# A change to a kernel

A Trainium2 kernel in raw Bass. Each change is traced through the code before it is run; then its result is given, and at the end why.

## The inputs

From the reference program:

~~~python
D_MODEL = 1024
BATCH = 1
SEQ = 128
DEPTH = 4
DEC_BATCH = 1
DEC_SEQ = 256
PAST_LEN = 128
GRID_W = 64
N_MIXERS = 3
N_ATTN_LAYERS = (DEPTH + 2) // 3
N_CONV_LAYERS = (DEPTH + 1) // 3
N_HGRN_LAYERS = DEPTH // 3
N_MOD = 9
N_NORMS = 6
D_FF = 2816
FFN_RES = 0.5
ATTN_HEADS = 16
ATTN_KV_HEADS = 4
ATTN_GROUPS = ATTN_HEADS // ATTN_KV_HEADS
HEAD_DIM = 64
ATTN_DIM = ATTN_HEADS * HEAD_DIM
WINDOW = 128
BLOCK = 128
ATTN_SCALE = HEAD_DIM ** -0.5
ROPE_BASE = 10000.0
ROPE_PAIRS_PER_AXIS = HEAD_DIM // 4
CONV_WIDTH = 3
HGRN_HEADS = 8
HGRN_DK = 128
HGRN_DV = D_MODEL // HGRN_HEADS
HGRN_FD = HGRN_HEADS * HGRN_DK
CHUNK = 16
EPS = 1e-6
kernel_name = 'hybrid_diffusion_prefix_trunk_step'
_drawn_inputs = setup_inputs
def setup_inputs(seed: int = 0) -> dict:
    key = jax.random.key(seed)
    ks = jax.random.split(key, 24)
    nrm = lambda k, shape, s: jax.random.normal(k, shape, jnp.float32) * s
    D = D_MODEL
    qkv_dim = ATTN_DIM + 2 * ATTN_KV_HEADS * HEAD_DIM
    return {
        'x_prompt': nrm(ks[0], (BATCH, SEQ, D), 1.0),
        'x_sample': nrm(ks[1], (DEC_BATCH, DEC_SEQ, D), 1.0),
        'cache_k': nrm(ks[2], (DEC_BATCH, N_ATTN_LAYERS, PAST_LEN, ATTN_KV_HEADS, HEAD_DIM), 1.0),
        'cache_v': nrm(ks[3], (DEC_BATCH, N_ATTN_LAYERS, PAST_LEN, ATTN_KV_HEADS, HEAD_DIM), 1.0),
        'state_hgrn': nrm(ks[4], (DEC_BATCH, N_HGRN_LAYERS, 2, HGRN_HEADS, HGRN_DK, HGRN_DV), 0.5),
        'c': nrm(ks[5], (DEC_BATCH, D), 1.0),
        'c_ctx': nrm(ks[6], (D,), 1.0),
        'w_ada': nrm(ks[7], (DEPTH, D, N_MOD * D), 0.5 * D ** -0.5),
        'b_ada': nrm(ks[8], (DEPTH, N_MOD * D), 0.01),
        'norm_g': 1.0 + nrm(ks[9], (DEPTH, N_NORMS, D), 0.05),
        'w_ffn_in': nrm(ks[10], (DEPTH, 2, D, 2 * D_FF), D ** -0.5),
        'w_ffn_out': nrm(ks[11], (DEPTH, 2, D_FF, D), D_FF ** -0.5),
        'w_attn_qkv': nrm(ks[12], (N_ATTN_LAYERS, D, qkv_dim), D ** -0.5),
        'w_attn_o': nrm(ks[13], (N_ATTN_LAYERS, ATTN_DIM, D), ATTN_DIM ** -0.5),
        'attn_sink': nrm(ks[14], (N_ATTN_LAYERS, ATTN_HEADS), 1.0),
        'w_conv_in': nrm(ks[15], (N_CONV_LAYERS, D, 3 * D), D ** -0.5),
        'conv_w': nrm(ks[16], (N_CONV_LAYERS, CONV_WIDTH, D), CONV_WIDTH ** -0.5),
        'conv_b': nrm(ks[17], (N_CONV_LAYERS, D), 0.01),
        'w_conv_out': nrm(ks[18], (N_CONV_LAYERS, D, D), D ** -0.5),
        'w_hgrn_in': nrm(ks[19], (N_HGRN_LAYERS, D, 3 * HGRN_FD + 2 * D), D ** -0.5),
        'hgrn_lb': nrm(ks[20], (2, DEPTH, HGRN_FD), 1.0),
        'hgrn_norm_g': 1.0 + nrm(ks[21], (N_HGRN_LAYERS, HGRN_DV), 0.05),
        'w_hgrn_out': nrm(ks[22], (N_HGRN_LAYERS, D, D), D ** -0.5),
    }
def setup_inputs(seed=0):
    import zlib
    import numpy as np
    out = dict(_drawn_inputs(seed))
    spreads = {}
    factors = {'state_hgrn': 8.0, 'attn_sink': 8.0, 'conv_b': 22.205, 'hgrn_norm_g': 17.066}
    for name, (base, spread) in spreads.items():
        noise = np.random.default_rng([zlib.crc32(name.encode()), seed]).standard_normal(out[name].shape)
        drawn = base * np.exp(spread * noise) if base else spread * noise
        out[name] = jnp.asarray(drawn.astype(out[name].dtype))
    for name, factor in factors.items():
        out[name] = (out[name] * factor).astype(out[name].dtype)
    return out
~~~

## The kernel

This version passes the check below. Parts that the changes do not touch are left out, as marked.

~~~python
from contextlib import ExitStack
import numpy as np
import concourse.bass as bass
from concourse import mybir
F32 = mybir.dt.float32
F32R = mybir.dt.float32r
I32 = mybir.dt.int32
ALU = mybir.AluOpType
ACT = mybir.ActivationFunctionType
AX_X = mybir.AxisListType.X
P = 128
D = 1024
DC = D // P
TP, TS = 128, 256
T = TP + TS
# ... lines 16 to 20 left out
HEADS, KVH, HD = 16, 4, 64
EPS = 1e-6
GROUPS = ((0, TP), (TP, T))
# ... lines 24 to 80 left out
def build(nc, ins, outs, n_sub=12):
# ... lines 82 to 103 left out
    QKV_CHUNKS = [DC, DC + 1, 0, DC + 2, DC + 3] + list(range(1, DC))
# ... lines 105 to 114 left out
    def mixer_blocks(s):
        if sub_kind[s] == "attn":
            w_in, w_out = W["w_attn_qkv"][s // 9], W["w_attn_o"][s // 9]
            mine = [Phase(s, "qkv", 3, lambda i, j: col_block(w_in, QKV_CHUNKS[4 * i + j] * P))]
        elif sub_kind[s] == "conv":
# ... lines 120 to 175 left out
    def mod_cols(u):
        return slice(u * DC, (u + 1) * DC)
# ... lines 178 to 247 left out
    psum = [psum_stack.enter_context(nc.psum_tensor(f"bank{n}", [P, 512], F32)) for n in range(8)]
    sem_stack = ExitStack()
    def sem(name):
        return sem_stack.enter_context(nc.semaphore(name))
    raw_landed = [sem(f"raw_landed{n}") for n in range(RAW)]
    w_hi_made, w_lo_made, block_done = sem("w_hi_made"), sem("w_lo_made"), sem("block_done")
    bank_free = [sem(f"bank_free{n}") for n in range(4)]
    a_read, b_read, h2_hi_made, h2_lo_made = sem("a_read"), sem("b_read"), sem("h2_hi_made"), sem("h2_lo_made")
    ada_landed = [sem(f"ada_landed{n}") for n in range(DC // 2)]
    ada_first_in = [sem(f"ada_first_in{n}") for n in range(2 * DC)]
    fold_made, sums_made = sem("fold_made"), sem("sums_made")
    ada_used, rows_copied, rows_made = sem("ada_used"), sem("rows_copied"), sem("rows_made")
    ada_turned, mods_made = sem("ada_turned"), sem("mods_made")
    s_ready, g_ready, cols_step = sem("s_ready"), sem("g_ready"), sem("cols_step")
    g_written, g_landed = sem("g_written"), sem("g_landed")
    acc_done, squares_made, og_made, o_var_made, o_r_made = (
        sem("acc_done"), sem("squares_made"), sem("og_made"), sem("o_var_made"), sem("o_r_made"))
    h_lo_last, y_made, y_var_made, y_r_made, hn_made, hn_turned = (
        sem("h_lo_last"), sem("y_made"), sem("y_var_made"), sem("y_r_made"), sem("hn_made"), sem("hn_turned"))
    hf_low, hf_high = sem("hf_low"), sem("hf_high")
    h_low_made, h_high_made, h_lo_made = sem("h_low_made"), sem("h_high_made"), sem("h_lo_made")
    consts_in, consts_set = sem("consts_in"), sem("consts_set")
    vec_in, x_in = sem("vec_in"), sem("x_in")
    turn_done, turn_copied_v, turn_copied_a = sem("turn_done"), sem("turn_copied_v"), sem("turn_copied_a")
    cond_made = sem("cond_made")
    out_stored = sem("out_stored")
    def stores_until(s):
        return 2 * sub_kind[:s].count("attn")
    def need(eng, signal, n):
        if n > 0:
            eng.wait_ge(signal, n)
# ... lines 279 to 285 left out
    mix_hi_made, o_lo_made = sem("mix_hi_made"), sem("o_lo_made")
# ... lines 287 to 292 left out
    SCALE = HD ** -0.5
# ... lines 294 to 296 left out
    vt = put("vt", [P, NT, KVH * HD])
    pt2 = put("pt2", [P, KEYS])
    kc = put("kc", [P, KVH, P])
    vc = put("vc", [P, KVH * HD])
# ... lines 301 to 304 left out
    kc_raw = put("kc_raw", [P, KVH, 2, HD])
# ... lines 306 to 312 left out
    k_new = put("k_new", [P, KVH * HD])
    soft = put("soft", [P, 2, 16])
    rope_tmp = put("rope_tmp", [P, 2, TS])
    rot_m = attn_k[:, 0:P]
    dup_m = [attn_k[:, P * (1 + g):P * (2 + g)] for g in range(2)]
    duprot_m = [attn_k[:, P * (3 + g):P * (4 + g)] for g in range(2)]
    cos_t = attn_k[:, 5 * P:5 * P + TS]
    sin_t = attn_k[:, 5 * P + TS:5 * P + 2 * TS]
# ... lines 321 to 326 stand in the diff
    prob_made, soft_step, p_normed, pt_done = sem("prob_made"), sem("soft_step"), sem("p_normed"), sem("pt_done")
    pt_copied_v, pt_copied_a, pv_done = sem("pt_copied_v"), sem("pt_copied_a"), sem("pv_done")
    qkv_taken = sem("qkv_taken")
    def attn_number(s):
        return s // 9
    put = pool_of(span)
    conv_z = put("conv_z", [P, DC, T])
    conv_r = put("conv_r", [P, DC, T])
    conv_step = sem("conv_step")
# ... lines 336 to 365 left out
    def level_cols(lv):
        return slice(NT * 32 * (1 + lv % 2), NT * 32 * (2 + lv % 2))
    def evacuated(eng, s, p):
        bank = hgrn_bank(p)
# ... lines 370 to 373 left out
    def per_slot(name):
        return [sem(f"{name}{z}") for z in range(2)]
    mask_in, lb_step, sig_made = sem("mask_in"), sem("lb_step"), sem("sig_made")
# ... lines 377 to 390 left out
    def sp_core_start(sp, s):
# ... lines 392 to 400 left out
        elif sub_kind[s] == "hgrn":
            sp_hgrn_start(sp, s)
    def sp_core(sp, s):
# ... lines 404 to 408 left out
        elif sub_kind[s] == "hgrn":
            sp_hgrn_core(sp, s)
    def pe_core(pe, s):
        for x in range(4):
            pe.wait_ge(bank_free[x], use_end[s][x] + 1)
    ROPE_ORDER = [("k", 0), ("k", 1), ("q", 0), ("k", 2), ("k", 3)] + [("q", j) for j in range(1, DC)]
    FIRST_ROPES = 5
    Q_AT = {j: ROPE_ORDER.index(("q", j)) for j in range(DC)}
    def qkv_bank(p):
# ... lines 418 to 423 stand in the diff
    def pe_attn(pe, s, first_two, in_block, out_part):
        mm = nc.tensor.matmul
        a, mi, b0 = attn_number(s), mixer_number(s), first_block[s]
        taken = len(QKV_CHUNKS) * a
        def turn_cache():
            pe.wait_ge(attn_in, 16 * 5 * (a + 1))
            for g in range(KVH):
# ... lines 431 to 433 left out
        def turn_values():
            pe.wait_ge(qkv_taken, taken + 5)
# ... lines 436 to 443 left out
        def dup(g):
            if g == 0:
                pe.wait_ge(qkv_taken, taken + 1)
            elif g == 1:
                pe.wait_ge(attn_turn_copied, 4 * a + 1)
            else:
                pe.wait_ge(qkv_taken, taken + 2)
                pe.wait_ge(k_dup_copied, KVH * a + g - 1)
            mm(psum[4 + (g + 1) % 2][:, 0:T], dup_m[g % 2], qkv[:, DC + g // 2, :], start=True,
# ... lines 453 to 461 stand in the diff
            stat, src = (duprot_m[i % 2], DC + i // 2) if kind == "k" else (rot_m, i)
            mm(psum[rope_bank(n)][:, 0:TS], stat, qkv[:, src, TP:T], start=True, stop=True).then_inc(rope_rot, 1)
        def scores(j):
            g = 2 * j // (HEADS // KVH)
            pe.wait_ge(rope_add, ROPE * a + Q_AT[j] + 1)
            pe.wait_ge(k_dup_copied, KVH * a + g + 1)
            if j == 0:
                pe.wait_ge(qkv_taken, taken + 5)
            else:
                pe.wait_ge(score_read, HEADS * a + 2 * j)
            halves = [slice(0, HD), slice(HD, P)]
            q = [[qkv[half, j, t * P:(t + 1) * P] for t in range(NT)] for half in halves]
            for x, half in enumerate(halves):
                mm(psum[2 * x][:, 0:TS], q[x][1], kd[half, g, TP:T], start=True, stop=True)
            for x, half in enumerate(halves):
                mm(psum[2 * x + 1][:, 0:TS], q[x][2], kd[half, g, TP:T], start=True, stop=True)
# ... lines 478 to 481 left out
            for x, half in enumerate(halves):
                mm(psum[2 * x][:, T:T + P], q[x][0], kd[half, g, 0:TP], start=True, stop=True).then_inc(score_done, 1)
# ... lines 484 to 495 left out
        def values(c):
# ... lines 497 to 499 left out
            if c == 0:
                pe.wait_ge(rope_sin, ROPE * a + FIRST_ROPES)
            else:
                pe.wait_ge(mix_hi_made, DC * mi + c)
            cols = slice(g * HD, (g + 1) * HD)
            key = [vt[:, 1, cols], vt[:, 2, cols], vc[:, cols]]
            for x in range(2):
                lo = HD * x
                mm(psum[6][lo:lo + HD, 0:P], vt[:, 0, cols], pt[(2 * c + x) % 3][:, 3 * P:4 * P], start=True,
                   stop=True, tile_position=(0, lo))
            for blk in range(2):
                for k in range(3):
                    kt = 4 * blk + k
                    for x in range(2):
                        lo = HD * x
                        last = mm(psum[6][lo:lo + HD, (1 + blk) * P:(2 + blk) * P], key[k],
# ... lines 516 to 522 left out
        pe.wait_ge(qkv_taken, taken + 1)
        rotate(0)
        rotate(1)
        in_block(b0 + 3, qkv_bank(3))
        dup(1)
        rotate(2)
        dup(2)
        rotate(3)
        pe.wait_ge(qkv_taken, taken + 1)
        in_block(b0 + 4, qkv_bank(4))
        dup(3)
# ... lines 534 to 546 stand in the diff
                turn_probs(2 * j - 1)
            scores(j + 1)
        turn_probs(HEADS - 4)
        values(DC - 3)
        turn_probs(HEADS - 3)
        pe.wait_ge(score_read, HEADS * (a + 1))
        out_part(0, range(2))
# ... lines 554 to 561 left out
    def act_attn(act, s, split):
        A = nc.scalar.activation
        a, mi, b0 = attn_number(s), mixer_number(s), first_block[s]
        def take(p):
            act.wait_ge(block_done, b0 + p + 1)
            A(qkv[:, QKV_CHUNKS[p], :], psum[qkv_bank(p)][:, 0:T], ACT.Copy).then_inc(qkv_taken, 1)
        def copy_cache():
            act.wait_ge(attn_turned, 3 * a + 1)
            A(kc[:, :, :].rearrange("p g s -> p (g s)"), psum[4][:, :], ACT.Copy).then_inc(attn_turn_copied, 1)
        def copy_values():
            act.wait_ge(attn_turned, 3 * a + 2)
            A(vt[:, 0:2, :].rearrange("p n d -> p (n d)"), psum[4][:, :], ACT.Copy).then_inc(attn_turn_copied, 1)
            act.wait_ge(attn_turned, 3 * a + 3)
            A(vt[:, 2, :], psum[5][:, 0:2 * P], ACT.Copy).then_inc(attn_turn_copied, 1)
            A(k_new[:, :], psum[5][:, 2 * P:4 * P], ACT.Copy).then_inc(attn_turn_copied, 1)
        def copy_key(g):
            act.wait_ge(k_dup_done, KVH * a + g + 1)
            A(kd[:, g, :], psum[4 + (g + 1) % 2][:, 0:T], ACT.Copy).then_inc(k_dup_copied, 1)
        def copy_probs(h):
            act.wait_ge(pt_done, HEADS * a + h + 1)
            if h >= 3:
                act.wait_ge(pv_done, DC * a + (h - 3) // 2 + 1)
# ... lines 584 to 589 stand in the diff
                act.wait_ge(pt_done, HEADS * a + h - 2)
            neg = soft[:, h % 2, 3:6]
            for g in range(3):
                seg = slice(SEG_AT[g], SEG_AT[g] + SEG[g])
                A(pr[h % 3][:, seg], sm[:, h % 2, seg], ACT.Exp, bias=neg[:, g:g + 1], scale=SCALE,
                  accum_out=soft[:, h % 2, 6 + g:7 + g])
            A(soft[:, h % 2, 9:12], neg, ACT.Exp, bias=sink[:, h:h + 1]).then_inc(prob_made, 1)
        def output(c):
            act.wait_ge(pv_done, DC * a + c + 1)
            act.wait_ge(o_lo_made, DC * mi + c - 1 + CREDIT)
            A(tmp[:, 2 + c % 2, :], psum[6][:, 0:T], ACT.Copy)
            A(o_hi[:, c, :], psum[6][:, 0:T], ACT.Copy).then_inc(mix_hi_made, 1)
# ... lines 602 to 609 left out
        take(3)
        copy_key(1)
        copy_key(2)
        split(b0 + 9)
        take(4)
        copy_key(3)
        split(b0 + 10)
# ... lines 617 to 622 stand in the diff
                copy_probs(2 * j - 2)
            probs(2 * j + 1)
            if j >= 2:
                output(j - 2)
            if j >= 1:
                copy_probs(2 * j - 1)
            split(b0 + 11 + j)
# ... lines 630 to 632 left out
        copy_probs(HEADS - 3)
        probs(HEADS - 1)
        copy_probs(HEADS - 2)
        output(DC - 2)
        copy_probs(HEADS - 1)
        output(DC - 1)
    def dve_attn(dve, s, split):
# ... lines 640 to 650 stand in the diff
            if h >= 2:
                dve.wait_ge(prob_made, n - 1)
            x = h % 2
            for g in range(3):
                seg = slice(SEG_AT[g], SEG_AT[g] + SEG[g])
                src = psum[2 * x][:, seg] if g < 2 else psum[2 * x + 1][:, 0:T]
                last = V.tensor_tensor_reduce(sm[:, x, seg], src, band_t[:, seg], 1.0, sink8[:, h:h + 1],
# ... lines 658 to 660 left out
            V.tensor_scalar(soft[:, x, 3:6], soft[:, x, 0:3], -SCALE, None, ALU.mult).then_inc(neg_made, 1)
# ... lines 662 to 666 left out
        def normalize(h):
# ... lines 668 to 673 left out
            for g in range(3):
                seg = slice(SEG_AT[g], SEG_AT[g] + SEG[g])
                last = V.tensor_scalar(pr[h % 3][:, seg], pr[h % 3][:, seg], soft[:, x, 12 + g:13 + g], None, ALU.mult)
# ... lines 677 to 679 left out
        rope(0)
        rope(1)
        split(b0 + 8)
        rope(2)
        rope(3)
        split(b0 + 9)
        rope(4)
        dve.wait_ge(sink8_made, a + 1)
        for j in range(DC - 1):
# ... lines 689 to 696 stand in the diff
        maxima(HEADS - 2)
        maxima(HEADS - 1)
        copy_probs(HEADS - 3)
        normalize(HEADS - 2)
        split(b0 + 17)
        normalize(HEADS - 1)
        copy_probs(HEADS - 1)
        dve.wait_ge(out_stored, 16 * stores_until(s + 1))
    def gp_attn(gp, s):
        G = nc.gpsimd
# ... lines 707 to 716 stand in the diff
                            ALU.subtract).then_inc(o_lo_made, 1)
        gp.wait_ge(attn_in, 16 * 5 * (a + 1))
        G.tensor_scalar(sink8[:, :], sink[:, :], 1.0 / SCALE, None, ALU.mult).then_inc(sink8_made, 1)
        for n in range(FIRST_ROPES):
            cosine(n)
# ... lines 722 to 727 stand in the diff
        A = nc.scalar.activation
        ja, jb = 2 * half, 2 * half + 1
        block = ph.block0 + 4 * i
        if ph.kind == "conv_z":
            act.wait_ge(block_done, block + ja + 1)
            act.wait_ge(bank_free[jb], ph.use0[jb] + i + 1)
            A(tmp[:, half, :], psum[ja][:, 0:T], ACT.Copy).then_inc(bank_free[ja], 1)
    def dve_mix(dve, ph, i, half):
        V = nc.vector
        ja, jb = 2 * half, 2 * half + 1
        block = ph.block0 + 4 * i
        if ph.kind == "conv_z":
            c = 2 * i + half
            dve.wait_ge(bank_free[ja], ph.use0[ja] + i + 2)
            dve.wait_ge(block_done, block + jb + 1)
            V.tensor_tensor(conv_z[:, c, :], psum[jb][:, 0:T], tmp[:, half, :], ALU.mult).then_inc(bank_free[jb], 1)
# ... lines 744 to 747 left out
            V.tensor_scalar(r, z, tap(1), misc[:, bass.ds(CB + c, 1)], ALU.mult, ALU.add).then_inc(conv_step, 1)
            n = 5 * c + 1
            for q, (j, (lo, hi)) in enumerate([(0, g) for g in GROUPS] + [(2, g) for g in GROUPS]):
                dve.wait_ge(conv_step, n + (0 if q == 0 else q - 1))
                dst, src = (slice(lo + 1, hi), slice(lo, hi - 1)) if j == 0 else (slice(lo, hi - 1), slice(lo + 1, hi))
                V.scalar_tensor_tensor(out=conv_r[:, c, dst], in0=conv_z[:, c, src], scalar=tap(j),
                                       in1=conv_r[:, c, dst], op0=ALU.mult, op1=ALU.add).then_inc(conv_step, 1)
        elif ph.kind == "conv_g":
            for j in (ja, jb):
                c = 4 * i + j
                dve.wait_ge(block_done, block + j + 1)
# ... lines 759 to 761 left out
                V.tensor_tensor(tmp[:, j, :], psum[j][:, 0:T], conv_r[:, c, :], ALU.mult).then_inc(bank_free[j], 1)
                dve.wait_ge(bank_free[j], ph.use0[j] + i + 2)
                V.tensor_copy(o_hi[:, c, :], tmp[:, j, :]).then_inc(mix_hi_made, 1)
    def gp_mix(gp, ph, i):
        G = nc.gpsimd
        if ph.kind == "conv_g":
            for j in range(4):
                c = 4 * i + j
                gp.wait_ge(mix_hi_made, DC * mixer_number(ph.s) + c + 1)
                G.tensor_tensor(o_lo[:, c, :], tmp[:, j, :], o_hi[:, c, :].bitcast(F32),
                                ALU.subtract).then_inc(o_lo_made, 1)
    def gp_core(gp, s):
        if sub_kind[s] == "hgrn":
            gp_hgrn_core(gp, s)
        elif sub_kind[s] == "attn":
            gp_attn(gp, s)
# ... lines 778 to 788 left out
    def sp_hgrn_start(sp, s):
        sp.wait_ge(block_done, phases[s][0].block0 + 1)
# ... lines 791 to 793 left out
    def sp_hgrn_state_in(sp, i):
        for z in range(2):
            need(sp, o_done[z], i)
# ... lines 797 to 810 left out
    def pe_hgrn(pe, s, first_two, in_block, out_part):
        mm = nc.tensor.matmul
        ph = phases[s][0]
        def diagonal(z, i):
            pe.wait_ge(k_init[z], 2 * i + 2)
            pe.wait_ge(q_step[z], Q_STEPS * i + 2)
            need(pe, x_copied[z], i)
            for t in range(NT):
                for g in range(4):
                    rows = slice(t * P + 32 * g, t * P + 32 * g + 32)
# ... lines 821 to 824 left out
        def turn_v(z, i):
            evacuated(pe, s, SLOTS * i + 6 + z)
            need(pe, st_copied[z], i)
# ... lines 828 to 831 left out
        def level(z, i, lv):
# ... lines 833 to 837 left out
            if lv < LOW:
# ... lines 839 to 841 left out
                need(pe, merged[z], LOW * i + lv)
# ... lines 843 to 851 left out
            need(pe, o_step[z], i)
# ... lines 853 to 906 left out
        def step(i, k):
# ... lines 908 to 910 left out
            for z in range(2):
                if k < LEVELS:
                    level(z, i, k)
                elif k == LEVELS:
                    across(z, i)
                elif k == LEVELS + 1:
                    end_state(z, i)
            for z in range(2):
                if k == 0 and i > 0:
                    norm_sums(z, i - 1)
                elif k == 2 and i > 0:
                    norm_spread(z, i - 1)
                elif k == 3:
                    turn_v(z, i)
                elif k == LEVELS + 1:
# ... lines 926 to 946 left out
        for c in range(DC - TAIL):
            out_part(c, (1, 2))
            for z in range(2):
                if c == 0:
                    norm_sums(z, last_pair)
                elif c == 1:
                    norm_spread(z, last_pair)
    def act_lower_bound(act):
        A = nc.scalar.activation
        act.wait_ge(lb_step, 2)
        A(lb_exp[:, :, :, :], lb_exp[:, :, :, :], ACT.Exp).then_inc(lb_step, 1)
    def act_hgrn(act, s, split):
        A = nc.scalar.activation
# ... lines 960 to 962 left out
        def evacuate(p):
            kind, h = hgrn_block(p)
            bank = hgrn_bank(p)
            act.wait_ge(block_done, ph.block0 + p + 1)
            if kind == "v":
                A(hg_v[:, h, :], psum[bank][:, 0:T], ACT.Copy).then_inc(bank_free[bank], 1)
# ... lines 969 to 972 left out
        def keys(z, i):
            need(act, kr_turned[z], i)
            for d in range(DIRS):
                evacuated(act, s, SLOTS * i + 2 + 2 * d + z)
                A(hg_kr[z][:, d, :], hg_f[d][:, 2 * i + z, :], ACT.Identity, bias=ones[:, 0:1],
                  scale=-1.0).then_inc(k_init[z], 1)
        def weave(z, i, lv):
            if lv == 0:
                act.wait_ge(k_init[z], 2 * i + 2)
                need(act, scr_done[z], SCORE_STEPS * (i - 1) + 1 + LOW if i > 0 else 0)
# ... lines 983 to 985 left out
            A(hg_m[z][:, :], woven(hg_kr[z], 0, T, 1 << lv), ACT.Copy).then_inc(woven_made[z], 1)
        def diagonal(z, i):
            act.wait_ge(scr_done[z], SCORE_STEPS * i + 1)
            need(act, s_copied[z], 5 * i)
            A(hg_low[z][:, :, :].rearrange("p t q -> p (t q)"), psum[SCORE + z][:, 0:NT * 32],
              ACT.Copy).then_inc(diag_copied[z], 1)
        def values(z, i):
            act.wait_ge(v_turned[z], i + 1)
            A(hg_v[:, 2 * i + z, :], psum[BYTOKEN + z][:, 0:T], ACT.Copy).then_inc(vt_copied[z], 1)
        def scores(z, i):
            sc = hg_q[:, 2 * i + z, :]
            act.wait_ge(scr_done[z], SCORE_STEPS * i + 1 + LEVELS)
            A(sc, psum[OUT + z][:, 0:T], ACT.Copy).then_inc(s_copied[z], 1)
            act.wait_ge(merged[z], LOW * (i + 1))
            act.wait_ge(s_copied[z], 5 * i + 1)
            for g in range(4):
                rows = slice(32 * g, 32 * g + 32)
                A(sc[rows, :].rearrange("p (t q) -> p t q", t=NT)[:, :, rows], hg_low[z][rows, :, :],
                  ACT.Copy).then_inc(s_copied[z], 1)
        def far(z, i):
            act.wait_ge(kr_turned[z], i + 1)
            A(hg_f[1][:, 2 * i + z, 0:2 * P], psum[BYTOKEN + z][:, 0:2 * P], ACT.Copy).then_inc(kt_copied[z], 1)
            A(hg_f[0][:, 2 * i + z, 0:2 * P], psum[SCORE + z][:, 0:2 * P], ACT.Copy).then_inc(x_copied[z], 1)
        def end_state(z, i):
            act.wait_ge(st_done[z], i + 1)
            need(act, state_stored[z], 16 * i)
            A(hg_out[z][:, :, :].rearrange("p d v -> p (d v)"), psum[BYTOKEN + z][:, 0:2 * P],
              ACT.Copy).then_inc(st_copied[z], 1)
# ... lines 1014 to 1016 left out
        def high_part(z, i):
            act.wait_ge(o_step[z], i + 1)
            A(o_hi[:, 2 * i + z, :], tmp[:, 2 + z, :], ACT.Copy).then_inc(mix_hi_made, 1)
        def step(i, k):
            for z in range(2):
                if k == 0:
                    diagonal(z, i)
                elif k == 3:
                    values(z, i)
                elif k == LEVELS - 1:
                    scores(z, i)
                elif k == LEVELS:
                    far(z, i)
                elif k == LEVELS + 1:
                    end_state(z, i)
                elif k == LEVELS + 2 and i + 1 < PAIRS:
                    keys(z, i + 1)
                    weave(z, i + 1, 0)
            for z in range(2):
                if k == LEVELS + 1 and i >= 0:
                    squares(z, i)
                elif k == 3 and i > 0:
# ... lines 1039 to 1055 left out
    def dve_lower_bound(dve):
        V = nc.vector
# ... lines 1058 to 1063 left out
        V.tensor_tensor(lb_exp[:, :, :, :], row, cols(MAX).unsqueeze(2).to_broadcast([P, DIRS, DEPTH, HG]),
                        ALU.subtract).then_inc(lb_step, 1)
# ... lines 1066 to 1072 left out
        V.tensor_tensor(hg_lb[:, LOWER, :], hg_lb[:, TOP, :], hg_lb[:, SUM, :], ALU.mult).then_inc(lb_step, 1)
        dve.wait_ge(lb_step, 7)
        V.tensor_scalar(hg_lb[:, REST, :], hg_lb[:, LOWER, :], -1.0, 1.0, ALU.mult, ALU.add).then_inc(lb_step, 1)
    def dve_hgrn(dve, s, split):
        V = nc.vector
        mi = mixer_number(s)
        ph = phases[s][0]
        def evacuate(p):
# ... lines 1081 to 1085 left out
            if kind in ("ff", "fb"):
                d = 0 if kind == "ff" else 1
                V.tensor_scalar(hg_f[d][:, h, :], sig, hg_lb[:, 4, bass.ds(d * HG + h, 1)],
                                hg_lb[:, 3, bass.ds(d * HG + h, 1)], ALU.mult, ALU.add).then_inc(freed, 1)
            elif kind == "q":
                V.scalar_tensor_tensor(out=hg_q[:, h, :], in0=bank, scalar=P ** -0.5, in1=sig,
                                       op0=ALU.mult, op1=ALU.mult).then_inc(freed, 1)
            else:
                V.tensor_tensor(hg_g[:, h, :], bank, sig, ALU.mult).then_inc(freed, 1)
        def queries(z, i):
            need(dve, o_done[z], i)
            evacuated(dve, s, SLOTS * i + 4 + z)
            for d in range(DIRS):
                V.tensor_tensor(query(z, d), hg_q[:, 2 * i + z, :], hg_f[d][:, 2 * i + z, :],
                                ALU.mult).then_inc(q_step[z], 1)
        def level(z, i, lv):
# ... lines 1102 to 1106 left out
            for d in range(DIRS):
                part = halves(query(z, d), 1 << lv)[:, :, 1 - d]
                V.tensor_tensor(part, part, decay(z, d, h, lv, d), ALU.mult).then_inc(q_step[z], 1)
        def merge(z, i, lv):
            if lv == 0:
                dve.wait_ge(diag_copied[z], i + 1)
            need(dve, merged[z], LOW * i + lv)
# ... lines 1114 to 1116 left out
        def far(z, i):
# ... lines 1118 to 1120 left out
            for d in range(DIRS):
                part = query(z, d)[:, (2 - d) * P:(3 - d) * P]
                at = DECAYS[LEVELS - 1] + 1 + d
                V.tensor_scalar(part, part, hg_t[z][:, d, at:at + 1], None, ALU.mult).then_inc(q_step[z], 1)
        def gate(z, i):
# ... lines 1126 to 1129 left out
            V.scalar_tensor_tensor(out=tmp[:, 2 + z, :], in0=psum[OUT + z][:, 0:T], scalar=misc[:, NG:NG + 1],
                                   in1=hg_g[:, h, :], op0=ALU.mult, op1=ALU.mult).then_inc(o_gated[z], 1)
        def norm_variance(z, i):
            dve.wait_ge(o_var[z], i + 1)
            V.tensor_scalar(hg_r[z][:, 0:NT], psum[OUT + z][:, T:T + NT], 1.0 / P, EPS, ALU.mult,
                            ALU.add).then_inc(var_read[z], 1)
        def norm_diagonal(z, i):
            dve.wait_ge(root_made[z], i + 1)
            V.tensor_tensor(hg_v[:, 2 * i + z, :].rearrange("p (t q) -> p t q", t=NT),
                            ident.unsqueeze(1).to_broadcast([P, NT, P]),
                            hg_r[z][:, 4:4 + NT].unsqueeze(2).to_broadcast([P, NT, P]),
                            ALU.mult).then_inc(o_dg_made[z], 1)
        def norm_output(z, i):
            dve.wait_ge(o_spread[z], i + 1)
            dve.wait_ge(o_gated[z], i + 1)
            V.tensor_tensor(tmp[:, 2 + z, :], psum[OUT + z][:, 0:T], tmp[:, 2 + z, :], ALU.mult).then_inc(o_step[z], 1)
        def step(i, k):
# ... lines 1147 to 1149 left out
            for z in range(2):
                if k == 1 and i > 0:
                    norm_diagonal(z, i - 1)
                elif k == LEVELS:
                    far(z, i)
                elif k == LEVELS + 2 and i + 1 < PAIRS:
# ... lines 1156 to 1159 left out
            for z in range(2):
# ... lines 1161 to 1164 left out
                elif k == 2 and i > 0:
# ... lines 1166 to 1183 left out
    def gp_hgrn_core(gp, s):
        G = nc.gpsimd
        mi = mixer_number(s)
        gp.wait_ge(mods_made, units_end[s])
        def decays(z, i, lv):
            h = 2 * i + z
            if lv == 0:
                need(gp, q_step[z], Q_STEPS * i)
                gp.wait_ge(scr_done[z], SCORE_STEPS * i + 1)
                for d in range(DIRS):
                    f = hg_f[d][:, h, :].rearrange("p (n two) -> p n two", two=2)
                    G.tensor_tensor(hg_t[z][:, d, 0:DECAYS[1]], f[:, :, 0], f[:, :, 1],
                                    ALU.mult).then_inc(t_step[z], 1)
            else:
                gp.wait_ge(t_step[z], T_STEPS * i + 1 + lv)
                t = hg_t[z][:, :, DECAYS[lv - 1]:DECAYS[lv]].rearrange("p d (n two) -> p d n two", two=2)
                G.tensor_tensor(hg_t[z][:, :, DECAYS[lv]:DECAYS[lv + 1]], t[:, :, :, 0], t[:, :, :, 1],
                                ALU.mult).then_inc(t_step[z], 1)
        def level(z, i, lv):
            h = 2 * i + z
            if lv < LOW:
                gp.wait_ge(scr_done[z], SCORE_STEPS * i + 1)
                gp.wait_ge(woven_made[z], LOW * i + lv + 1)
            else:
                gp.wait_ge(scr_done[z], SCORE_STEPS * i + 2 + lv)
            need(gp, k_step[z], K_STEPS * i + 2 * lv)
            if lv > 0:
                gp.wait_ge(t_step[z], T_STEPS * i + 1 + lv)
            for d in range(DIRS):
                part = halves(hg_kr[z][:, d, :], 1 << lv)[:, :, d]
                G.tensor_tensor(part, part, decay(z, d, h, lv, 1 - d), ALU.mult).then_inc(k_step[z], 1)
        def norm_root(z, i):
            gp.wait_ge(var_read[z], i + 1)
            G.tensor_tensor(hg_r[z][:, 4:4 + NT], hg_r[z][:, 0:NT], m_half, ALU.pow).then_inc(root_made[z], 1)
        def low_part(z, i):
            h = 2 * i + z
            gp.wait_ge(mix_hi_made, DC * mi + h + 1)
            G.tensor_tensor(o_lo[:, h, :], tmp[:, 2 + z, :], o_hi[:, h, :].bitcast(F32),
                            ALU.subtract).then_inc(o_lo_made, 1)
        for i in range(PAIRS):
            for lv in range(LEVELS):
# ... lines 1225 to 1228 left out
                for z in range(2):
                    if lv == 0 and i > 0:
                        norm_root(z, i - 1)
                    elif lv == 3 and i > 0:
# ... lines 1233 to 1240 left out
    def tokens(t):
        return slice(t * P, (t + 1) * P)
# ... lines 1243 to 1247 left out
    def columns(n):
        return slice(n * D // 2, (n + 1) * D // 2)
# ... lines 1250 to 1252 left out
    def _(sp):
        def load_block(b):
            need(sp, w_lo_made, b - RAW + 1)
# ... lines 1256 to 1271 left out
        def read_gains(s):
            sp.wait_ge(g_written, 16 * (s + 1))
            need(sp, og_made, 2 * NT * s)
            src = g_dram[s:s + 1].rearrange("s g c p -> s (g c p)").to_broadcast([P, 2 * D])
            sp.dma_start(g_rows[:, :, :].rearrange("p g d -> p (g d)"), src).then_inc(g_landed, 16)
        def sub_layer(s):
# ... lines 1278 to 1283 left out
            for b in range(n_blocks(s)):
# ... lines 1285 to 1293 left out
                elif b == (3 if sub_kind[s] == "attn" else 12):
                    sp_core_start(sp, s)
                elif sub_kind[s] == "hgrn" and b % SLOTS == 4 and b > 2 * SLOTS:
# ... lines 1297 to 1337 left out
    def _(pe):
        mm = nc.tensor.matmul
        def in_block(b, bank):
# ... lines 1341 to 1348 left out
            last.then_inc(block_done, 1)
        def first_blocks(s, banks):
            b0, n = first_block[s], 2 * NT * (s + 1)
            for pair in range(DC // 2):
                pe.wait_ge(h_low_made if pair < 2 else h_high_made, n - 1 + pair % 2)
                rest = slice(P, T)
# ... lines 1355 to 1361 left out
            for half in (1, 0):
                pe.wait_ge(h_lo_made, (NT - 1) * (2 * (s + 1) - half))
                pe.wait_ge(h_lo_last, 2 * (s + 1) - half)
                for j, bank in enumerate(banks):
# ... lines 1366 to 1368 left out
                    if half == 0:
                        last.then_inc(block_done, 1)
# ... lines 1371 to 1395 left out
        def out_block(s, c, b, tiles=range(NT)):
# ... lines 1397 to 1402 left out
            if t == NT - 1:
                last.then_inc(block_done, 1)
# ... lines 1405 to 1411 left out
        def out_tail(s, chunks, b):
# ... lines 1413 to 1415 left out
            for t in range(NT):
                for n, i in late_last if t == 0 else order:
# ... lines 1418 to 1422 left out
                    if t == NT - 1 and n == 1:
                        last.then_inc(block_done, 1)
                    elif i == TAIL - 1:
# ... lines 1426 to 1428 left out
            if e < N_SUB:
                turn_normed(e, 1)
                if sub_kind[s] == "ffn":
                    pe.wait_ge(a_read, FC * (ffn_number(s) + 1))
                    pe.wait_ge(b_read, FC * (ffn_number(s) + 1))
                    need(pe, mods_made, units_end[s])
# ... lines 1435 to 1446 left out
        def fold_columns(u, bank):
            pe.wait_ge(sums_made, sum_number[u])
            need(pe, mods_made, u)
# ... lines 1450 to 1485 left out
        def mixer(s):
# ... lines 1487 to 1499 left out
            for p in range(n_in):
                if p == 1:
                    first_blocks(s, (0, 1))
                elif p > 1:
# ... lines 1504 to 1524 left out
        for half in range(4):
            if half % 2 == 1:
                pe.wait_ge(rows_copied, half // 2 + 1)
            elif half > 0:
# ... lines 1529 to 1533 left out
            if half % 2 == 1:
                need(pe, mods_made, half // 2)
# ... lines 1536 to 1544 left out
    def _(act):
        A = nc.scalar.activation
        def split(b):
# ... lines 1548 to 1550 left out
            need(act, block_done, b - RING + 1)
            A(w_hi[:, b % RING, :], raw[:, b % RAW, :], ACT.Copy).then_inc(w_hi_made, 1)
        def ada_copy(half, bank):
# ... lines 1554 to 1556 left out
            A(ada_rows[:, :], psum[bank][:, 0:ADA_COLS], ACT.Copy).then_inc(rows_copied, 1)
        def ffn(s):
            b0, n0 = first_block[s], FC * ffn_number(s)
            split_to = 6
            for f in range(FC):
# ... lines 1562 to 1564 left out
                act.wait_ge(block_done, b0 + at_a(f) + 1)
# ... lines 1566 to 1589 left out
        def out_squares(e, t, n):
# ... lines 1591 to 1593 left out
            else:
                act.wait_ge(block_done, first_block[e])
# ... lines 1596 to 1659 left out
        def turn_copy(n, dst, src):
            act.wait_ge(turn_done, n + 1)
            A(dst, src, ACT.Copy).then_inc(turn_copied_a, 1)
# ... lines 1663 to 1681 left out
    def _(dve):
        V = nc.vector
        def split(b):
# ... lines 1685 to 1687 left out
            V.tensor_tensor(w_lo[:, b % RING, :], raw[:, b % RAW, :], w_hi[:, b % RING, :].bitcast(F32),
                            ALU.subtract).then_inc(w_lo_made, 1)
# ... lines 1690 to 1694 left out
        def fold_slab(u, k):
# ... lines 1696 to 1699 left out
            for g in range(2):
                slab, c, acc = ada_raw[:, n % (DC // 2), :], cond[:, k, g:g + 1], fold[:, g, :]
                if k == 0:
                    V.tensor_scalar(acc, slab, c, None, ALU.mult).then_inc(fold_made, 1)
# ... lines 1704 to 1712 left out
        def mod_add(u, bank, at=0):
# ... lines 1714 to 1717 left out
        def ffn(s):
# ... lines 1719 to 1721 left out
            for f in range(FC):
# ... lines 1723 to 1727 left out
                dve.wait_ge(block_done, b0 + at_b(f) + 1)
                need(dve, h2_lo_made, n0 + f - 1)
                V.tensor_tensor(tmp[:, 2 + f % 2, :], psum[7][:, 0:T], tmp[:, f % 2, :], ALU.mult).then_inc(b_read, 1)
                dve.wait_ge(b_read, n0 + f + 1)
                if f >= H2:
                    dve.wait_ge(block_done, b0 + at_o(f - H2) + 1)
# ... lines 1734 to 1762 left out
        def gated(e, t, n):
# ... lines 1764 to 1766 left out
            V.tensor_tensor(og[:, t % 2, columns(n)], psum[2 * t + n][:, :], g_rows[:, group_of(t), columns(n)],
                            ALU.mult).then_inc(og_made, 1)
# ... lines 1769 to 1781 left out
        def normed(e, t):
# ... lines 1783 to 1785 left out
            for n in range(2):
                V.tensor_scalar(hn[:, t % 2, columns(n)], y[:, t, columns(n)], y_r[:, t:t + 1], None,
                                ALU.mult).then_inc(hn_made, 1)
# ... lines 1789 to 1803 left out
        def lo_last(e, half):
# ... lines 1805 to 1807 left out
            V.tensor_tensor(h_lo[:, ks, tokens(t)], hf[:, t, ks, :], h_hi[:, ks, tokens(t)].bitcast(F32),
                            ALU.subtract).then_inc(h_lo_last, 1)
# ... lines 1810 to 1883 left out
    def _(gp):
        G = nc.gpsimd
        cols_n = [0]
        def scale_gains(s):
            gp.wait_ge(mods_made, 3 * s + 2)
# ... lines 1889 to 1892 left out
            G.tensor_tensor(s_cols[:, :, :], mod[:, mod_cols(3 * s + 1), :], g, ALU.mult).then_inc(cols_step, 1)
            gp.wait_ge(cols_step, n)
            G.tensor_tensor(s_cols[:, :, :], s_cols[:, :, :], g, ALU.add).then_inc(s_ready, 1)
        def out_gains(s):
            gp.wait_ge(mods_made, 3 * s + 3)
# ... lines 1898 to 1900 left out
            if s % 3 == 1:
                G.tensor_tensor(g_out[:, :, :], m, g, ALU.mult).then_inc(g_ready, 1)
                return
            n = cols_n[0] = cols_n[0] + 1
            G.tensor_tensor(g_out[:, :, :], m, g, ALU.mult).then_inc(cols_step, 1)
            gp.wait_ge(cols_step, n)
            G.tensor_scalar(g_out[:, :, :], g_out[:, :, :], 0.5, None, ALU.mult).then_inc(g_ready, 1)
# ... lines 1908 to 1911 left out
        def out_root(e, t):
            gp.wait_ge(o_var_made, NT * (e - 1) + t + 1)
            G.tensor_tensor(o_r[:, t:t + 1], o_var_t[:, t:t + 1], m_half[:, 0:1], ALU.pow).then_inc(o_r_made, 1)
        def y_root(e, t):
            gp.wait_ge(y_var_made, NT * e + t + 1)
            G.tensor_tensor(y_r[:, t:t + 1], y_var_t[:, t:t + 1], m_half[:, 0:1], ALU.pow).then_inc(y_r_made, 1)
        def lo_half(e, t, half):
            gp.wait_ge(h_high_made if half else h_low_made, 2 * (NT * e + t) + 2)
            ks = slice(4 * half, 4 * half + 4)
            G.tensor_tensor(h_lo[:, ks, tokens(t)], hf[:, t, ks, :], h_hi[:, ks, tokens(t)].bitcast(F32),
                            ALU.subtract).then_inc(h_lo_made, 1)
        def boundary(e):
# ... lines 1924 to 1930 left out
            elif e < N_SUB:
# ... lines 1932 to 1934 left out
                gp.wait_ge(h_high_made, 2 * (NT * e + NT - 2) + 2)
# ... lines 1936 to 1941 left out
        def ffn(s):
            n0 = FC * ffn_number(s)
            for f in range(FC):
                if f == FC - TAIL:
                    gains(s)
                gp.wait_ge(h2_hi_made, n0 + f + 1)
                G.tensor_tensor(h2_lo[:, f % H2, :], tmp[:, 2 + f % 2, :], h2_hi[:, f % H2, :].bitcast(F32),
                                ALU.subtract).then_inc(h2_lo_made, 1)
# ... lines 1950 to 1962 left out
        gp.sem_inc(o_lo_made, CREDIT)
        gp.wait_ge(turn_copied_a, 2)
        gp.wait_ge(turn_copied_v, 3)
        gp.wait_ge(consts_set, 2)
# ... lines 1967 to 1993 left out
~~~

## The check

Each version is built for the chip and then run in the instruction-level simulator with its race detector on. The run must end, and the outputs must be finite and agree with the reference within bounds. A version can fail by a data race, a semaphore race, a deadlock, NaN or inf, wrong values, a read of memory that it has not written, or a refusal by the build. The simulator fills memory that was never written with NaN and refuses most reads of bytes that still belong to an earlier tile.

## Change 1, to the kernel above

~~~diff
--- before.py
+++ after.py
@@ -321,6 +321,7 @@
     band_t = attn_k[:, 5 * P + 2 * TS:]
     ROPE = KVH + DC
     attn_in, attn_turned, attn_turn_copied = sem("attn_in"), sem("attn_turned"), sem("attn_turn_copied")
+    rope_swapped, rope_low = sem("rope_swapped"), sem("rope_low")
     rope_rot, k_dup_done, k_dup_copied = sem("rope_rot"), sem("k_dup_done"), sem("k_dup_copied")
     rope_cos, rope_sin, rope_add = sem("rope_cos"), sem("rope_sin"), sem("rope_add")
     sink8_made, score_done, score_read, neg_made = sem("sink8_made"), sem("score_done"), sem("score_read"), sem("neg_made")
@@ -418,6 +419,9 @@
         return p if p < 4 else 0 if p == 4 else 7
     def rope_bank(n):
         return 6 + n % 2 if n < FIRST_ROPES else 7
+    SWAPS = len(ROPE_ORDER) - FIRST_ROPES
+    def quarter(q):
+        return slice(32 * q, 32 * q + 32)
     def rope_dst(n):
         kind, i = ROPE_ORDER[n]
         return kd[:, i, TP:T] if kind == "k" else qkv[:, i, TP:T]
@@ -453,9 +457,7 @@
                stop=True).then_inc(k_dup_done, 1)
         def rotate(n):
             kind, i = ROPE_ORDER[n]
-            if n >= FIRST_ROPES:
-                pe.wait_ge(qkv_taken, taken + n + 1)
-            elif n >= 2:
+            if n >= 2:
                 pe.wait_ge(rope_sin, ROPE * a + n - 1)
                 if kind == "q":
                     pe.wait_ge(qkv_taken, taken + 3)
@@ -534,13 +536,16 @@
         rotate(4)
         scores(0)
         for j in range(DC - 1):
-            pe.wait_ge(rope_sin, ROPE * a + FIRST_ROPES + j - (1 if j == 0 else 0))
+            if j == 0:
+                pe.wait_ge(rope_sin, ROPE * a + FIRST_ROPES - 1)
+            else:
+                pe.wait_ge(rope_sin, ROPE * a + FIRST_ROPES + j)
+                pe.wait_ge(rope_swapped, SWAPS * a + j)
             in_block(b0 + FIRST_ROPES + j, 7)
             if j == 0:
                 turn_values()
             else:
                 turn_probs(2 * j - 2)
-            rotate(FIRST_ROPES + j)
             if j >= 2:
                 values(j - 2)
             if j >= 1:
@@ -584,6 +589,11 @@
             A(pt[h % 3][:, 0:512], psum[4][:, :], ACT.Copy).then_inc(pt_copied_a, 1)
             if h % 2 == 0:
                 A(pt[h % 3][:, 512:KEYS], psum[5][:, 0:KEYS - 512], ACT.Copy).then_inc(pt_copied_v, 1)
+        def swap(n):
+            need(act, rope_add, ROPE * a + n - 1)
+            for q in range(2, 4):
+                last = A(rope_tmp[quarter(q), n % 2, :], psum[7][quarter(q ^ 1), TP:T], ACT.Copy, scale=-1.0)
+            last.then_inc(rope_swapped, 1)
         def probs(h):
             act.wait_ge(neg_made, HEADS * a + h + 1)
             if h >= 3:
@@ -617,6 +627,7 @@
         for j in range(DC - 1):
             probs(2 * j)
             take(FIRST_ROPES + j)
+            swap(FIRST_ROPES + j)
             if j == 0:
                 copy_values()
             else:
@@ -640,11 +651,22 @@
         V = nc.vector
         a, b0 = attn_number(s), first_block[s]
         def rope(n):
-            dve.wait_ge(rope_rot, ROPE * a + n + 1)
+            dve.wait_ge(rope_rot, FIRST_ROPES * a + n + 1)
             V.tensor_tensor(rope_tmp[:, n % 2, :], psum[rope_bank(n)][:, 0:TS], sin_t, ALU.mult).then_inc(rope_sin, 1)
             dve.wait_ge(rope_cos, ROPE * a + n + 1)
             dve.wait_ge(rope_sin, ROPE * a + n + 1)
             V.tensor_tensor(rope_dst(n), rope_dst(n), rope_tmp[:, n % 2, :], ALU.add).then_inc(rope_add, 1)
+        def turned(n):
+            dve.wait_ge(rope_swapped, SWAPS * a + n - FIRST_ROPES + 1)
+            for q in range(2):
+                last = V.tensor_tensor(rope_tmp[quarter(q), n % 2, :], psum[7][quarter(q ^ 1), TP:T],
+                                       sin_t[quarter(q ^ 1), :], ALU.mult)
+            last.then_inc(rope_sin, 1)
+        def rope_end(n):
+            dve.wait_ge(rope_cos, ROPE * a + n + 1)
+            dve.wait_ge(rope_sin, ROPE * a + n + 1)
+            dve.wait_ge(rope_low, SWAPS * a + n - FIRST_ROPES + 1)
+            V.tensor_tensor(rope_dst(n), rope_dst(n), rope_tmp[:, n % 2, :], ALU.subtract).then_inc(rope_add, 1)
         def maxima(h):
             n = HEADS * a + h
             dve.wait_ge(score_done, n + 1)
@@ -689,8 +711,9 @@
             maxima(2 * j)
             maxima(2 * j + 1)
             normalize(2 * j)
-            rope(FIRST_ROPES + j)
+            turned(FIRST_ROPES + j)
             split(b0 + 10 + j)
+            rope_end(FIRST_ROPES + j)
             if j >= 1:
                 copy_probs(2 * j - 1)
             normalize(2 * j + 1)
@@ -707,10 +730,19 @@
         a, mi = attn_number(s), mixer_number(s)
         def cosine(n):
             kind, i = ROPE_ORDER[n]
-            gp.wait_ge(rope_rot, ROPE * a + n + 1)
+            if n < FIRST_ROPES:
+                gp.wait_ge(rope_rot, FIRST_ROPES * a + n + 1)
+            else:
+                gp.wait_ge(qkv_taken, len(QKV_CHUNKS) * a + n + 1)
             if kind == "k":
                 gp.wait_ge(k_dup_copied, KVH * a + i + 1)
             G.tensor_tensor(rope_dst(n), rope_dst(n), cos_t, ALU.mult).then_inc(rope_cos, 1)
+        def sine_low(n):
+            gp.wait_ge(rope_swapped, SWAPS * a + n - FIRST_ROPES + 1)
+            gp.wait_ge(rope_cos, ROPE * a + n + 1)
+            low = rope_tmp[HD:P, n % 2, :]
+            G.tensor_tensor(low, low, sin_t[HD:P, :], ALU.mult).then_inc(rope_low, 1)
+            gp.wait_ge(rope_low, SWAPS * a + n - FIRST_ROPES + 1)
         def low_part(c):
             gp.wait_ge(mix_hi_made, DC * mi + c + 1)
             G.tensor_tensor(o_lo[:, c, :], tmp[:, 2 + c % 2, :], o_hi[:, c, :].bitcast(F32),
@@ -722,6 +754,7 @@
         for j in range(DC + 2):
             if j < DC - 1:
                 cosine(FIRST_ROPES + j)
+                sine_low(FIRST_ROPES + j)
             if j >= 2:
                 low_part(j - 2)
     def act_mix(act, ph, i, half):
~~~

### Trace

1. The hunks in order:
   - Two semaphores are added, `rope_swapped` and `rope_low`.
   - `SWAPS = len(ROPE_ORDER) - FIRST_ROPES` is 12 - 5 = 7, and `quarter(q)` names 32 partitions.
   - `rotate` loses its `qkv_taken` wait for n >= 5.
   - The PE loop loses `rotate(FIRST_ROPES + j)` and gains a `rope_swapped` wait before bank 7 is refilled.
   - ACT gains `swap(n)`: bank 7 columns TP:T into rows 64-127 of `rope_tmp`, negated. It is called after `take`.
   - DVE's `rope` now counts `rope_rot` by 5 per layer. `turned` and `rope_end` replace `rope` for n >= 5.
   - GpSimd's `cosine` waits on `qkv_taken` for n >= 5, and `sine_low` multiplies rows 64-127.

2. Indices. `ROPE_ORDER[5+j]` is ("q", j+1), and `QKV_CHUNKS[5+j]` is j+1. So block n and rope n concern the same chunk: n=5 is chunk 1, n=8 is chunk 4, n=11 is chunk 7. `qkv_bank(p)` is 7 for p >= 5. `in_block` leaves T = 384 columns there, of which TP:T is the 256 sample columns. This matches `rope_dst(n)` and the width TS of `rope_tmp`.

3. Does the sign come out the same? The old form was x*cos + rot(x)*`sin_t`. The new one subtracts `rope_tmp`.
   - Rows of quarters 2 and 3 hold -x[q^1], times `sin_t` of their own rows; after subtraction they add x[q^1]*sin_t[q].
   - Rows of quarters 0 and 1 hold x[q^1]*sin_t[q^1]; subtraction gives -x[q^1]*sin_t[q^1].
   - The two forms agree exactly when sin_t[q^1] = -sin_t[q], that is, when the sign is folded into `sin_t` and `rot_m` is a plain swap of 32-row quarters.

   The constants' construction is left out. The asymmetry of signs makes sense only with it. No printed line contradicts it.

4. Are the operands legal? `turned` reads `psum[7]` and `sin_t` from the same quarter: rows 32-63 for q=0, rows 0-31 for q=1. It has only one PSUM input, which the Trainium skill's PSUM page allows, and only the output starts elsewhere. `swap` reads rows 96-127 into 64-95 and rows 64-95 into 96-127. `ACT.Copy` with `scale=-1.0` fits the ScalarE page, where an ACTIVATE applies func to scale * in + bias. `sine_low` touches SBUF only, with both inputs starting at partition 64. `rope_end` has both inputs starting at partition 0.

5. Bank 7, first trip j=0. PE waits `rope_sin >= 12a + 4`, so rope(1) and rope(3), the early users of bank 7, have read it; rope(4) uses bank 6. `in_block` writes and increments `block_done`. ACT's `take(5)` waits for that, and `swap(5)` follows on the same queue. Can DVE read while ACT reads the same bank? `turned(5)` waits `rope_swapped >= 7a + 1`, raised by the second copy of `swap`. The earlier ACT reads precede it in ACT's strict FIFO, so the two engines are not in the bank together.

6. Bank 7, refills. At j=1 PE waits `rope_sin >= 12a + 6`, reached by `turned(5)`, and `rope_swapped >= 7a + 1`, reached by `swap(5)`. At j=3 the values are 12a + 8 and 7a + 3; at j=6 they are 12a + 11 and 7a + 6. Each names the previous trip's last readers. With the old `qkv_taken` wait gone, `take(4+j)` is still covered, since it precedes `swap(4+j)` on ACT. After j=6, `scores(7)` waits `rope_add >= 12a + Q_AT[7] + 1 = 12a + 12`, which follows the last readers before later work can reuse the bank.

7. Does anything else lose protection with the removed `qkv_taken` wait? `scores(j+1)` reads both the prompt and sample columns of chunk j+1. It waits for `rope_add` of n = 5+j, set by `rope_end`, which waits `rope_cos`, set by `cosine`, which waits `qkv_taken >= 12a + n + 1`. The whole `take` is therefore ordered before the scores. `cosine` no longer needs the PE read finished, because no matmul now reads unrotated chunk n.

8. `rope_tmp` slots. Slot n%2 was last used by n-2. `swap(n)` waits `rope_add >= 12a + n - 1`, meaning ropes 0 to n-2 have finished. For n=5 that is rope(3), slot 1; for n=6 rope(4), slot 0; for n=8 `rope_end(6)`; for n=11 `rope_end(9)`. Rows 64-127 go ACT, then GpSimd (`rope_swapped`), then DVE (`rope_low`). Rows 0-63 are written by `turned` after `rope_swapped`, which carries the same older wait. `rope_end` needs both `rope_sin` and `rope_low` at n's count, so every row is written before it is read.

9. Counts over two layers. `rotate` now runs only for n=0..4, so `rope_rot` grows by 5 per layer; both consumers use `FIRST_ROPES * a + n + 1`. `rope_sin`, `rope_cos` and `rope_add` still grow by 12: `rope_sin` and `rope_add` five from `rope`, seven from the new functions, and `rope_cos` twelve from `cosine`. `rope_swapped` and `rope_low` grow by 7. For a=1, n=5 the waits are 8, and 7 were given by layer 0. Each of these semaphores has one incrementing engine.

10. Is there a cycle? At trip j DVE does `turned`, `split(b0+10+j)`, `rope_end`. ACT issued its part of that split in trip j-1 (or before the loop), ahead of `swap(5+j)`, so the split does not depend on the pending `rope_end`. GpSimd does `cosine`, `sine_low`, then `low_part(j-2)`, so this trip's `rope_low` waits only on `low_part(j-3)` of the prior trip. That needs ACT's `output(j-3)`, in ACT's trip j-1, and hence PE's `values(j-3)`, issued before `scores(j)`. None of these needs `rope_end(5+j)`.

11. ACT's new wait looks back two ropes: at j=2, `swap(7)` needs `rope_end(5)`. DVE does that in trip 0, before the `maxima(4)` that ACT's own `probs(4)` already required. At j=6, `swap(11)` needs `rope_end(9)`, trip 4, likewise earlier. At j=0 it needs rope(3), which precedes the loop. No cycle closes.

12. Space grows only by two semaphores. The total against the 256 of the Trainium skill's overview cannot be formed from the printed lines.

13. Weighing. No printed line fails. The riskiest new access is the next `in_block` overwriting bank 7 under ACT's and DVE's direct reads; `pe.wait_ge(rope_swapped, SWAPS * a + j)` together with the `rope_sin` wait closes it. What remains is the layout of the left-out `sin_t` and `rot_m`, which would show as wrong values. A pass is forecast.

Verdict before the run: it passes the check (chance of passing: 84 in 100).

### Result

The version passed the check. It also gave the right result on a Trainium2 chip.

## Why change 1 passed

A near version failed with a data race:

~~~text
PsumBankConflict: PSUM bank conflict (core 0): Activation READ(bank7) and the earlier DVE READ(bank7) both use PSUM bank 7, partitions 0-31, and nothing orders them: the earlier instruction is DVE instruction #330 and engine Activation is only synchronized with DVE instructions through #316.
Prior Instruction I-26610 : DVE TensorTensor out=[dt.float32@rope_tmp_111_set+16640:[[512, 32], [1, 256]]] in=[dt.float32@bank7_set+128:[[512, 32], [1, 256]], dt.float32@attn_k_101_set+896:[[2048, 32], [1, 256]]] op=AluOpType.mult  update:S[rope_sin]++1
[cut]
~~~

From that version to this one:

~~~diff
--- before.py
+++ after.py
@@ -658,5 +658,5 @@
             V.tensor_tensor(rope_dst(n), rope_dst(n), rope_tmp[:, n % 2, :], ALU.add).then_inc(rope_add, 1)
         def turned(n):
-            dve.wait_ge(block_done, b0 + n + 1)
+            dve.wait_ge(rope_swapped, SWAPS * a + n - FIRST_ROPES + 1)
             for q in range(2):
                 last = V.tensor_tensor(rope_tmp[quarter(q), n % 2, :], psum[7][quarter(q ^ 1), TP:T],
@@ -740,6 +740,8 @@
         def sine_low(n):
             gp.wait_ge(rope_swapped, SWAPS * a + n - FIRST_ROPES + 1)
+            gp.wait_ge(rope_cos, ROPE * a + n + 1)
             low = rope_tmp[HD:P, n % 2, :]
             G.tensor_tensor(low, low, sin_t[HD:P, :], ALU.mult).then_inc(rope_low, 1)
+            gp.wait_ge(rope_low, SWAPS * a + n - FIRST_ROPES + 1)
         def low_part(c):
             gp.wait_ge(mix_hi_made, DC * mi + c + 1)
~~~

The easiest break is bank 7: ACT and DVE both read it before, but now they read the same fill of it. `take(n)` reads all 128 partitions, `swap(n)` reads 64-127, and `turned(n)` reads 0-63. This version holds because `turned` begins with `dve.wait_ge(rope_swapped, SWAPS * a + n - FIRST_ROPES + 1)`. That count comes from the second copy of `swap(n)`, which follows `take(n)` on ACT's strict FIFO queue, so ACT's reads are over before DVE's start. ACT's next read of the bank is behind a new `block_done`, and PE refills bank 7 only after `rope_sin` and `rope_swapped`.

The near version waited there for `block_done` instead. That orders DVE after PE but not against ACT. Its message names a DVE multiply that reads bank 7 from column 128 on partitions 0-31 and updates `rope_sin`: the q = 1 half of `turned`. Output offset 16640 = 32 * 512 + 256 is partition 32, slot 1, so n is odd. The ACT instruction is not printed; it is likely `take`, since `swap` never reads partitions 0-31.

The deciding rule stands in the message and in the Trainium skill's PSUM page: two engines may not be in one bank and quadrant at once, reads against reads included. The near version on a chip: not run.

The trace in hindsight. The forecast was right. Step 5 decided it, asking whether DVE can read while ACT reads and closing on `rope_swapped`; step 6 covered the refills. One statement in step 10 is false. Step 10 says "this trip's `rope_low` waits only on `low_part(j-3)` of the prior trip"; its increment also waits for `rope_swapped` from `swap(5+j)` and for `cosine(5+j)`, itself behind `qkv_taken`. No cycle follows, since those ACT steps precede `rope_end(5+j)` and do not need it. The other numbers recount correctly. Step 3 rested on the left-out layout of `sin_t` and `rot_m`, and step 12 on a semaphore total that cannot be formed; the correct result and the build settle both.

To carry over. When a change lets a second engine read a PSUM bank directly, check that its reads are ordered against the other engine's reads of the same bank and quadrant, not merely after the matmul that filled it.
